# A change to a kernel

A Trainium2 kernel in Tile. Each change is traced through the code before it is run; then its result is given, and at the end why.

## The inputs

From the reference program:

~~~python
D_MODEL = 1024
BATCH = 1
SEQ = 1024
DEPTH = 1
N_META = 16
S5_WIDTH = D_MODEL // 2
S5_GROUP = 16
S5_GROUPS = S5_WIDTH // S5_GROUP
S5_STATE = 64
N_HEADS = D_MODEL // 128
HEAD_DIM = 64
V_DIM = 2 * HEAD_DIM
ATTN_WIDTH = N_HEADS * V_DIM
QK_WIDTH = N_HEADS * 2 * HEAD_DIM
REL_BUCKETS = 32
REL_MAX_DIST = 128
Q_BLOCK = 128
D_FF = 4 * D_MODEL
EPS = 1e-6
OFF_U = 0
OFF_Q = OFF_U + S5_WIDTH
OFF_K = OFF_Q + QK_WIDTH
OFF_V = OFF_K + QK_WIDTH
OFF_GS = OFF_V + ATTN_WIDTH
OFF_GA = OFF_GS + D_MODEL
IN_COLS = OFF_GA + D_MODEL
kernel_name = "hybrid_s5_diffattn_gated_encoder"
~~~

The reference program's inputs, by name, type and shape:

~~~text
x: float32 [1, 1024, 1024]
meta_tokens: float32 [16, 1024]
rel_bias_table: float32 [32, 8]
norm_mix: float32 [1, 1024]
w_in: float32 [1, 1024, 5632]
s5_lambda_re: float32 [1, 2, 32, 64]
s5_lambda_im: float32 [1, 2, 32, 64]
s5_log_step: float32 [1, 2, 32]
s5_b_re: float32 [1, 2, 32, 64, 16]
s5_b_im: float32 [1, 2, 32, 64, 16]
s5_c_re: float32 [1, 2, 32, 16, 64]
s5_c_im: float32 [1, 2, 32, 16, 64]
s5_d: float32 [1, 512]
w_glu_a: float32 [1, 512, 1024]
w_glu_b: float32 [1, 512, 1024]
q_norm: float32 [1, 64]
k_norm: float32 [1, 64]
lambda_q1: float32 [1, 64]
lambda_k1: float32 [1, 64]
lambda_q2: float32 [1, 64]
lambda_k2: float32 [1, 64]
attn_subln: float32 [1, 128]
w_attn_out: float32 [1, 1024, 1024]
w_o: float32 [1, 1024, 1024]
norm_ff: float32 [1, 1024]
w_ff1: float32 [1, 1024, 4096]
w_ff2: float32 [1, 4096, 1024]
~~~

## The kernel

This version passes the check below. Parts that the changes do not touch are left out, as marked.

~~~python
import math
from contextlib import ExitStack
import concourse.bass as bass
import concourse.tile as tile
from concourse import mybir
from concourse._compat import with_exitstack
from concourse.masks import make_identity
F32 = mybir.dt.float32
F32R = mybir.dt.float32r
I32 = mybir.dt.int32
AF = mybir.ActivationFunctionType
ALU = mybir.AluOpType
AX = mybir.AxisListType
PSUM = bass.MemoryType.PSUM
DRAM = bass.MemoryType.DRAM
NM = 16
S = 1024
L = NM + S
D = 1024
KD = D // 128
H = 8
EPS = 1e-6
NT = S // 128
SG = 32
NJ = L // 8
OFF_U, OFF_Q, OFF_K, OFF_V, OFF_GS, OFF_GA = 0, 512, 1536, 2560, 3584, 4608
NREL = 2064
LAM_INIT = 0.8 - 0.6 * math.exp(-0.3 * 0)
def _ins(ap, pos, n):
    dims = [list(v) for v in ap.ap]
    dims.insert(pos, [0, n])
    return bass.AP(ap.tensor, ap.offset, dims)
def _rev(ap, dim=-1):
    dims = [list(v) for v in ap.ap]
    st, n = dims[dim]
    dims[dim] = [-st, n]
    return bass.AP(ap.tensor, ap.offset + st * (n - 1), dims)
def _f(ap):
    return ap.bitcast(F32)
@with_exitstack
def tile_hybrid_encoder(ctx, tc, A, out, dbg=None, stop=None):
    nc = tc.nc
    dbg = dbg or {}
    ctx.enter_context(tc.manual_schedule())
    cst = ctx.enter_context(tc.tile_pool(name="cst", bufs=1))
    wp = ctx.enter_context(tc.tile_pool(name="wp", bufs=2))
    dr = ctx.enter_context(tc.tile_pool(name="dr", bufs=1, space=DRAM))
    def dram(name, shape):
        return dr.tile(shape, F32, tag=name, name=name)
    qd = dram("qd", [H, 2, 128, S])
    kd = dram("kd", [H, 2, 128, L])
    vhd = dram("vhd", [L, D])
    vld = dram("vld", [L, D])
    gd = dram("gd", [2, D, S])
    ud = dram("ud", [512, 8, NJ])
    yd = dram("yd", [SG, 128, 128])
    td = dram("td", [H, NREL])
    gyd = dram("gyd", [D, S])
    od = dram("od", [H, 128, S])
    idn = cst.tile([128, 128], F32, tag="idn", name="idn")
    make_identity(nc, idn)
    V = nc.vector
    def mul(o, a, b):
        V.tensor_tensor(out=o, in0=a, in1=b, op=ALU.mult)
    def split(hi, lo, src, eng=None):
        nc.scalar.copy(hi, src)
        (eng or nc.vector).tensor_tensor(out=lo, in0=src, in1=_f(hi), op=ALU.subtract)
    def mm3(o, l, r, start, stop):
        nc.tensor.matmul(o, l[0], r[0], start=start, stop=False)
        nc.tensor.matmul(o, l[1], r[0], start=False, stop=False)
        nc.tensor.matmul(o, l[0], r[1], start=False, stop=stop)
    def rsqrt(pool, m, shape, name, iters=3):
        y = pool.tile(shape, F32, tag=name + "y", name=name + "y")
        a = pool.tile(shape, F32, tag=name + "a", name=name + "a")
        nc.vector.tensor_scalar(out=y.bitcast(I32), in0=m.bitcast(I32), scalar1=-0.5, scalar2=float(0x5F3759DF),
                                op0=ALU.mult, op1=ALU.add)
        for _ in range(iters):
            nc.vector.tensor_tensor(out=a, in0=y, in1=y, op=ALU.mult)
            nc.vector.scalar_tensor_tensor(out=a, in0=a, scalar=-0.5, in1=m, op0=ALU.mult, op1=ALU.mult)
            nc.vector.scalar_tensor_tensor(out=y, in0=a, scalar=1.5, in1=y, op0=ALU.add, op1=ALU.mult)
        return y
    def exact_exp(pool, o, x, shape, name):
        k = pool.tile(shape, F32, tag="ee_k", name=name + "k")
        r = pool.tile(shape, F32, tag="ee_r", name=name + "r")
        p = pool.tile(shape, F32, tag="ee_p", name=name + "p")
        ti = pool.tile(shape, I32, tag="ee_i", name=name + "i")
        v = nc.vector
        v.tensor_scalar(out=r, in0=x, scalar1=-87.0, scalar2=88.0, op0=ALU.max, op1=ALU.min)
        v.tensor_scalar(out=k, in0=r, scalar1=1.0 / math.log(2.0), scalar2=12582912.0, op0=ALU.mult, op1=ALU.add)
        v.tensor_scalar(out=k, in0=k, scalar1=-12582912.0, scalar2=None, op0=ALU.add)
        v.scalar_tensor_tensor(out=r, in0=k, scalar=-0.693359375, in1=r, op0=ALU.mult, op1=ALU.add)
        v.scalar_tensor_tensor(out=r, in0=k, scalar=2.12194440e-4, in1=r, op0=ALU.mult, op1=ALU.add)
# ... lines 93 to 98 left out
    def weave(main, *sides):
        total = sum(w for w, _ in main)
        done = [0] * len(sides)
        t = 0.0
        for w, fn in main:
            fn()
            t += w
            for i, s in enumerate(sides):
                while done[i] < len(s) and done[i] + 1 <= len(s) * t / total + 1e-9:
                    s[done[i]]()
                    done[i] += 1
        for i, s in enumerate(sides):
            for fn in s[done[i]:]:
                fn()
    def steps_of(gen, n):
        return [lambda: next(gen, None) for _ in range(n)]
    wviews = []
    wtile = {}
    def add_w(*views):
        wviews.append(views)
        return len(wviews) - 1
    def w_dma(i, h):
        if i < len(wviews):
            raw = wp.tile([128, 1024], F32, tag="raw", name=f"raw{i}_{h}")
            v = wviews[i][h]
            nc.sync.dma_start(raw.rearrange("p (a b) -> p a b", a=v.shape[1]), v)
            wtile[i, h] = raw
    def w_hi_part(i, h):
        if i < len(wviews):
            if h == 0:
                wtile[i] = (wp.tile([128, 2, 1024], F32R, tag="wh", name=f"wh{i}"),
                            wp.tile([128, 2, 1024], F32R, tag="wl", name=f"wl{i}"))
            nc.scalar.copy(wtile[i][0][:, h], wtile[i, h])
    def w_lo_part(i, h, eng):
        if i < len(wviews):
            hi, lo = wtile[i]
            eng.tensor_tensor(out=lo[:, h], in0=wtile.pop((i, h)), in1=_f(hi[:, h]), op=ALU.subtract)
    def w_split(i, h, eng=None):
        w_hi_part(i, h)
        w_lo_part(i, h, eng or nc.vector)
    def w_next(i, h):
        w_split(i + 1, h)
        w_dma(i + 2, h)
    def unit(i, steps):
        n = len(steps)
        at_ = {max(1, n // 6): 0, max(2, n // 2): 1}
        outl = []
        for j, (w, fn) in enumerate(steps):
            outl.append((w, fn))
            if j + 1 in at_:
                outl.append((0.0, lambda h=at_[j + 1]: w_next(i, h)))
        return outl
    def w8(i, k, c0, n):
        return [z[:, k // 4, 256 * (k % 4) + c0:256 * (k % 4) + c0 + n] for z in wtile[i]]
    def cols(w, c0):
        v = w[:, c0:c0 + 256].rearrange("(h k p) n -> h p k n", h=2, p=128)
        return add_w(v[0], v[1])
    w_in = A["w_in"][0]
    U_V = [cols(w_in, OFF_V + 256 * u) for u in range(2)]
    U_U = [cols(w_in, OFF_U + 256 * u) for u in range(2)]
    U_V += [cols(w_in, OFF_V + 256 * u) for u in range(2, 4)]
    U_G = [cols(w_in, OFF_GS + 256 * u) for u in range(7)]
    U_K, U_Q = [], []
    for u in range(4):
        U_K.append(cols(w_in, OFF_K + 256 * u))
        U_Q.append(cols(w_in, OFF_Q + 256 * u))
    U_G.append(cols(w_in, OFF_GS + 256 * 7))
    U_Y = []
    for u in range(4):
        U_Y.append(add_w(*[A[x_][0][:, 256 * u:256 * u + 256].rearrange("(k p) n -> p k n", p=128)
                           for x_ in ("w_glu_a", "w_glu_b")]))
    U_A = [cols(A["w_attn_out"][0], 256 * u) for u in range(4)]
    U_O = [[cols(A["w_o"][0], 256 * u) for u in range(4)] for _ in range(2)]
    U_1, U_2 = {}, {}
    def add_ff2(f):
        v = A["w_ff2"][0][256 * f:256 * f + 256, :].rearrange("(k p) n -> k p n", p=128)
        U_2[f] = add_w(*[v[k].rearrange("p (a n) -> p a n", a=1) for k in range(2)])
# ... lines 176 to 181 left out
    hp = pa.enter_context(tc.tile_pool(name="hp", bufs=1))
    vg = pa.enter_context(tc.tile_pool(name="vg", bufs=2))
    hnh = hp.tile([128, KD, L], F32R, tag="hnh", name="hnh")
    hnl = hp.tile([128, KD, L], F32R, tag="hnl", name="hnl")
    PP = {}
    def psum(**bufs):
        if "c" in PP:
            PP["c"].close()
        PP["c"] = ExitStack()
        PP["p"] = PP["c"].enter_context(tc.tile_pool(name="ppa", bufs=1, space=PSUM))
        PP["n"] = bufs
    def pst(shape, tag, name):
        return PP["p"].tile(shape, F32, tag=tag, name=name, bufs=PP["n"][tag])
    def acc_tile(shape, name):
        return pst(shape, "acc", name)
    psum(acc=3, tp=2, sm=1)
    def tok_group(i, c0):
        ps = acc_tile([128, 256], "ps")
        for k in range(KD):
            mm3(ps, (hnh[:, k, c0:c0 + 128], hnl[:, k, c0:c0 + 128]), w8(i, k, 0, 256), k == 0, k == KD - 1)
        return ps
    def chan_group(i, c, t0, n):
        ps = acc_tile([128, n], "ps")
        for k in range(KD):
            mm3(ps, w8(i, k, 128 * c, 128), (hnh[:, k, t0:t0 + n], hnl[:, k, t0:t0 + n]), k == 0, k == KD - 1)
        return ps
    def v_steps(u):
        def step(t):
            c0 = NM + 128 * t if t < NT else 0
            P = 128 if t < NT else NM
            ps = tok_group(U_V[u], c0)
            vh = vg.tile([128, 256], F32R, tag="vh", name="vh")
            vl = vg.tile([128, 256], F32R, tag="vl", name="vl")
            split(vh[:P], vl[:P], ps[:P])
            nc.scalar.dma_start(vhd[c0:c0 + P, 256 * u:256 * u + 256], _f(vh[:P]))
            nc.scalar.dma_start(vld[c0:c0 + P, 256 * u:256 * u + 256], _f(vl[:P]))
        return [(2.6, lambda t=t: step(t)) for t in range(NT + 1)]
    def gate_steps(u):
        def step(c, t):
            n0 = 256 * u + 128 * c
            ps = chan_group(U_G[u], c, NM + 512 * t, 512)
            gt = vg.tile([128, 512], F32, tag="gt", name="gt")
            nc.scalar.activation(gt, ps, AF.Tanh, scale=0.5)
            nc.scalar.dma_start(gd[n0 // D, n0 % D:n0 % D + 128, 512 * t:512 * t + 512], gt)
        return [(5.1, lambda c=c, t=t: step(c, t)) for c in range(2) for t in range(2)]
    def u_steps(u):
        ut = {}
        def step(c, t0, n):
            if t0 == 0:
                ut[c] = prm.tile([128, 8, NJ], F32, tag="ut", name="ut", bufs=1)
            ps = chan_group(U_U[u], c, t0, n)
            nc.scalar.copy(ut[c][:, :, t0 // 8:(t0 + n) // 8], ps.rearrange("p (j t) -> p t j", t=8))
            if t0 + n == L:
                nc.scalar.dma_start(ud[256 * u + 128 * c:256 * u + 128 * c + 128], ut[c])
        return [(3.6, lambda c=c, t0=t0, n=n: step(c, t0, n)) for c in range(2)
                for t0, n in ((0, 344), (344, 352), (696, 344))]
    KEEP = ("pgr", "pgi", "phr", "phi", "bt1", "bt2", "ct1", "ct2", "e2", "rho", "dd")
    def pt(name, shape=(128, 64), tag=None):
        return (s5p if name in KEEP else prm).tile(list(shape), F32, tag=tag or name, name=name)
    def s5_params(P):
        nats = {}
        for nm_, src in (("lr", "s5_lambda_re"), ("li", "s5_lambda_im")):
            nats[nm_] = pt(nm_ + "n", (64, 2, 64))
            for h in range(2):
                nc.sync.dma_start(nats[nm_][:, h], A[src][0].rearrange("r g p -> (r g) p"))
        ls = pt("ls")
        nc.sync.dma_start(ls, A["s5_log_step"].rearrange("o r g -> o (r g)").to_broadcast([128, 64]))
        yield
        l1, l2 = pt("l1", (128, 64, 16)), pt("l2", (128, 64, 16))
        for h in range(2):
            o = slice(64 * h, 64 * h + 64)
            nc.sync.dma_start(l1[o], A["s5_b_im" if h else "s5_b_re"][0].rearrange("r g p c -> p (r g) c"))
            nc.sync.dma_start(l2[o], A["s5_b_re" if h else "s5_b_im"][0].rearrange("r g p c -> p (r g) c"))
# ... lines 255 to 259 left out
        yield
        for nm_ in ("lr", "li"):
            nat = nats[nm_]
            tp = pst([128, 64], "sm", "tp" + nm_)
            nc.tensor.transpose(tp, nat.rearrange("g h p -> g (h p)"), idn[0:64, 0:64])
            P[nm_] = pt(nm_)
            nc.scalar.copy(P[nm_], tp)
        lr, li = P["lr"], P["li"]
        dt, al, th, mag = pt("dt"), pt("al"), pt("th"), pt("mag")
# ... lines 269 to 276 left out
        V.tensor_scalar(out=kk, in0=th, scalar1=1.0 / (2 * math.pi), scalar2=12582912.0, op0=ALU.mult, op1=ALU.add)
        V.tensor_scalar(out=kk, in0=kk, scalar1=-12582912.0, scalar2=None, op0=ALU.add)
        r0 = rr[:, 0]
        V.scalar_tensor_tensor(out=r0, in0=kk, scalar=-6.28125, in1=th, op0=ALU.mult, op1=ALU.add)
        V.scalar_tensor_tensor(out=r0, in0=kk, scalar=-1.9340515136718750e-3, in1=r0, op0=ALU.mult, op1=ALU.add)
        V.scalar_tensor_tensor(out=r0, in0=kk, scalar=-1.2556659146e-6, in1=r0, op0=ALU.mult, op1=ALU.add)
        V.tensor_scalar(out=r0, in0=r0, scalar1=-3.1415925, scalar2=3.1415925, op0=ALU.max, op1=ALU.min)
        V.tensor_scalar(out=rr[:, 1], in0=r0, scalar1=0.5, scalar2=None, op0=ALU.mult)
        sn = pt("sn", (128, 2, 64))
        nc.scalar.activation(sn, rr, AF.Sin)
# ... lines 287 to 308 left out
        for nm_, src in (("r", pr), ("i", pi)):
# ... lines 310 to 339 left out
        G = nc.gpsimd
# ... lines 341 to 365 left out
            def even(ap):
                return ap[o].rearrange("p (r g e) -> p r g e", r=2, e=2)[:, :, :, gp]
# ... lines 368 to 398 left out
    GB = 4
    def s5_tile(tag, shape, b, bufs=1):
        return s5.tile(shape, F32, tag=tag, name=f"{tag}{b}", bufs=bufs)
    def s5_mats(P, b, which):
        g0 = GB * b
        G = nc.gpsimd
        tm = s5_tile("tm", [128, GB, 8, 16], b)
        o = P[which, b] = s5_tile(which, [128, 2, GB, 128], b)
        xr, xi, m1, m2 = [P[z] for z in (("gr", "gi", "b1", "b2") if which == "Gm" else ("hr", "hi", "c1", "c2"))]
        for d in range(2):
            c = slice(32 * d + g0, 32 * d + g0 + GB)
            o4 = o[:, d].rearrange("p g (t c) -> p g t c", t=8)
            G.tensor_tensor(out=o4, in0=_ins(xr[:, c, :], 3, 16), in1=_ins(m1[:, c, :], 2, 8), op=ALU.mult)
            G.tensor_tensor(out=tm, in0=_ins(xi[:, c, :], 3, 16), in1=_ins(m2[:, c, :], 2, 8), op=ALU.mult)
            G.tensor_tensor(out=o4, in0=o4, in1=tm, op=ALU.add)
    def s5_load(P, b):
        U = P["U", b] = s5_tile("U", [128, GB, NJ], b, 2)
        for t in range(8):
            nc.sync.dma_start(U[16 * t:16 * t + 16],
                              ud[64 * b:64 * b + 64, t, :].rearrange("(g c) j -> c g j", c=16))
    def s5_table(P, b):
        TC, TS = s5_tile("TC", [128, 2, 2, NJ], b), s5_tile("TS", [128, 2, 2, NJ], b)
# ... lines 421 to 439 left out
    def s5_batch(P, b):
        g0 = GB * b
        def tl(tag, shape, bufs=1):
            return s5_tile(tag, shape, b, bufs)
# ... lines 444 to 457 left out
        GT = tl("GT", [128, 2, GB, 128])
        for d in range(2):
            ps = pst([128, GB, 128], "sm", "pg")
            for g in range(GB):
                nc.tensor.transpose(ps[:, g], Gm[:, d, g], idn)
            nc.scalar.copy(GT[:, d], ps)
        V.tensor_tensor(out=kt[:, :, 112:128], in0=kt[:, :, 112:128], in1=P["dd"][:, g0:g0 + GB], op=ALU.add)
        if b + 1 < 8:
            s5_mats(P, b + 1, "Gm")
        yield
        M = tl("M", [128, GB, 128])
# ... lines 469 to 471 left out
        for gp in range(2):
            for d in range(2):
                ps = pst([128, 2, NJ], "sm", "px")
                for pr_ in range(2):
                    nc.tensor.matmul(ps[:, pr_], GT[:, d, 2 * pr_ + gp], U[:, 2 * pr_ + gp], start=True, stop=True)
                o = slice(64 * gp, 64 * gp + 64)
                nc.scalar.copy(Xr[o, d], ps[0:64])
                nc.scalar.copy(Xi[o, d], ps[64:128])
        yield
        TC, TS = P["T", b]
# ... lines 482 to 491 left out
        V.tensor_tensor(out=fl(Xi), in0=fl(Xi), in1=fl(Xr), op=ALU.subtract)
        for src, dst in ((t5, Rr), (Xi, Ri)):
            for pr_ in range(2):
                for d in range(2):
                    rho = P["rho"][:, d, 2 * b + pr_:2 * b + pr_ + 1].to_broadcast([128, NJ])
                    i_, o_ = src[:, d, pr_, :], dst[:, d, pr_, 0:NJ]
                    if d:
                        i_, o_ = _rev(i_), _rev(o_)
                    V.tensor_tensor_scan(out=o_, data0=rho, data1=i_, initial=0.0, op0=ALU.mult, op1=ALU.add)
        yield
        MT = tl("MT", [128, GB, 128])
        ps = pst([128, GB, 128], "sm", "pm")
        for g in range(GB):
            nc.tensor.transpose(ps[:, g], M[:, g], idn)
        nc.scalar.copy(MT, ps)
        Sx = tl("Sx", [128, 2, GB, 128])
        for o, x1, t1_, x2, t2_, op in ((0, Rr, TC, Ri, TS, ALU.subtract), (64, Ri, TC, Rr, TS, ALU.add)):
            for d in range(2):
# ... lines 510 to 513 left out
                for gp in range(2):
                    oo = slice(64 * gp, 64 * gp + 64)
                    dst = Sx[o:o + 64, d].rearrange("p (r e) j -> p r e j", e=2)[:, :, gp, 0:n]
                    V.tensor_tensor(out=dst, in0=t5[oo, d, :, 0:n], in1=q4[oo, d, :, 0:n], op=op)
        V.memset(Sx[:, 1, :, 127:128], 0.0)
        yield
        if b + 1 < 8:
            s5_table(P, b + 1)
        yield
        py = pst([128, GB, 128], "sm", "py")
        for g in range(GB):
            nc.tensor.matmul(py[:, g], MT[:, g], U[:, g, 2:NJ], start=True, stop=False)
            nc.tensor.matmul(py[:, g], Hm[:, 0, g], Sx[:, 0, g], start=False, stop=False)
            nc.tensor.matmul(py[:, g], Hm[:, 1, g], Sx[:, 1, g], start=False, stop=True)
        yt = tl("yt", [128, GB, 128], 2)
        y2 = tl("y2", [128, GB, 128])
        nc.scalar.activation(y2, py, AF.Square)
        V.tensor_scalar(out=y2, in0=y2, scalar1=0.044715, scalar2=1.0, op0=ALU.mult, op1=ALU.add)
        mul(y2, y2, py)
        yield
        nc.scalar.activation(y2, y2, AF.Tanh, scale=math.sqrt(2.0 / math.pi))
        y2f, ytf, pyf = (z.rearrange("p g j -> p (g j)") for z in (y2, yt, py))
        V.scalar_tensor_tensor(out=ytf, in0=y2f, scalar=1.0, in1=pyf, op0=ALU.add, op1=ALU.mult)
        nc.sync.dma_start(yd[g0:g0 + GB].rearrange("g p j -> p g j"), yt)
        yield
    nlam = cst.tile([128, 1], F32, tag="nlam", name="nlam")
    sub = cst.tile([128, 1], F32, tag="sub", name="sub")
    def bias_and_lambda(bp):
        nc.sync.dma_start(sub, A["attn_subln"].rearrange("o p -> p o"))
        oh = bp.tile([32, NREL], F32, tag="oh", name="oh")
        tb = bp.tile([32, H], F32, tag="tb", name="tb")
        ts = bp.tile([H, NREL], F32, tag="ts", name="ts")
        nc.sync.dma_start(oh, A["onehot"])
        nc.sync.dma_start(tb, A["rel_bias_table"])
        lq = bp.tile([128, 2, 2, 64], F32, tag="lq", name="lq")
        for z, names in enumerate((("lambda_q1", "lambda_q2"), ("lambda_k1", "lambda_k2"))):
            for a, nm_ in enumerate(names):
                nc.sync.dma_start(lq[:, z, a], A[nm_].to_broadcast([128, 64]))
        yield
        V.tensor_scalar(out=sub, in0=sub, scalar1=1.0 - LAM_INIT, scalar2=None, op0=ALU.mult)
        for c in range(0, NREL, 512):
            n = min(512, NREL - c)
# ... lines 556 to 560 left out
        le = bp.tile([128, 2], F32, tag="le", name="le")
        mul(lq[:, 0], lq[:, 0], lq[:, 1])
        V.tensor_reduce(out=le, in_=lq[:, 0], axis=AX.X, op=ALU.add)
        ex = bp.tile([128, 2], F32, tag="ex", name="ex")
# ... lines 565 to 568 left out
    s5p = ps5.enter_context(tc.tile_pool(name="s5p", bufs=1))
    pxp = ExitStack()
    xp = pxp.enter_context(tc.tile_pool(name="xp", bufs=1))
    nmb = xp.tile([128, D], F32, tag="nmb", name="nmb")
    ms = xp.tile([128, NT + 1], F32, tag="ms", name="ms")
# ... lines 574 to 576 left out
    def x_dma(i):
        xs.append(xp.tile([128, D], F32, tag="xt", name="xt", bufs=NT + 1))
        nc.sync.dma_start(xs[i][:128 if i < NT else NM],
                          A["x"][0, 128 * i:128 * i + 128, :] if i < NT else A["meta_tokens"])
    def x_sq(i):
        P = 128 if i < NT else NM
        jk = xp.tile([128, D], F32, tag="jk", name="jk")
        nc.scalar.activation(jk[:P], xs[i][:P], AF.Square, accum_out=ms[:P, i:i + 1])
    def x_rs(a, b):
        V.tensor_scalar(out=ms[:, a:b], in0=ms[:, a:b], scalar1=1.0 / D, scalar2=EPS, op0=ALU.mult, op1=ALU.add)
        r_ = rsqrt(xp, ms[:, a:b], [128, b - a], f"xr{a}")
        for i in range(a, b):
            rx[i] = r_[:, i - a:i - a + 1]
    def x_norm(i):
        if i <= NT:
            P = 128 if i < NT else NM
            V.scalar_tensor_tensor(out=xs[i][:P], in0=xs[i][:P], scalar=rx[i][:P], in1=nmb[:P], op0=ALU.mult, op1=ALU.mult)
    def x_T(i):
        if i <= NT:
            P = 128 if i < NT else NM
            c0 = NM + 128 * i if i < NT else 0
            tp = pst([128, KD, 128], "tp", "tpx")
            for k in range(KD):
                nc.tensor.transpose(tp[:, k, :P], xs[i][:P, 128 * k:128 * k + 128], idn[:P, :P])
            split(hnh[:, :, c0:c0 + P], hnl[:, :, c0:c0 + P], tp[:, :, :P])
    gen_b = bias_and_lambda(xp)
    x_dma(0)
    nc.scalar.dma_start(nmb, A["norm_mix"].to_broadcast([128, D]))
    next(gen_b)
    w_dma(0, 0)
    w_dma(0, 1)
# ... lines 608 to 651 left out
    prm = pprm.enter_context(tc.tile_pool(name="prm", bufs=1))
# ... lines 653 to 665 left out
    s5 = ps5.enter_context(tc.tile_pool(name="s5", bufs=1))
# ... lines 667 to 670 left out
    for b in range(8):
        side.append(lambda b=b: P5.__setitem__(("gen", b), s5_batch(P5, b)))
        side += [lambda b=b: next(P5["gen", b], None) for _ in range(8)]
    main = unit(U_V[2], v_steps(2)) + unit(U_V[3], v_steps(3))
    for u in range(7):
# ... lines 676 to 680 left out
    kq = pkq.enter_context(tc.tile_pool(name="kq", bufs=2, side="right"))
    pqk = pa.enter_context(ExitStack())
    qk = pqk.enter_context(tc.tile_pool(name="qk", bufs=2))
    qk_w = qk.tile([128, 1], F32, tag="qw", name="qw", bufs=1)
    raws = {}
    kw = qk.tile([128, 1], F32, tag="kw", name="kw")
# ... lines 687 to 690 left out
    def qk_sums(u, is_k, t0, t1):
        raw, ms = raws[u, is_k]
        sq = qk.tile([128, 5, 256], F32, tag="sq", name="sq", bufs=1)[:, 0:t1 - t0]
        nc.scalar.activation(sq, raw[:, t0:t1, :], AF.Square)
        V.tensor_reduce(out=ms[:, 4 * t0:4 * t1], in_=sq.rearrange("p t (m d) -> p (t m) d", d=64), axis=AX.X, op=ALU.add)
    def qk_steps(u, is_k):
        nt = NT + 1 if is_k else NT
        def step(t):
            if t == 0:
                raws[u, is_k] = (qk.tile([128, NT + 1, 256], F32, tag="qraw", name="qraw"),
                                 qk.tile([128, 4 * (NT + 1)], F32, tag="ms", name="ms"))
            ps = tok_group((U_K if is_k else U_Q)[u], NM + 128 * t if t < NT else 0)
            nc.scalar.copy(raws[u, is_k][0][:, t, :], ps)
            if t == 3:
                qk_sums(u, is_k, 0, 4)
        return [(2.6, lambda t=t: step(t)) for t in range(nt)]
    def qk_post(u, is_k):
        nt = NT + 1 if is_k else NT
        qk_sums(u, is_k, 4, nt)
        raw, ms = raws.pop((u, is_k))
        ms = ms[:, 0:4 * nt]
        V.tensor_scalar(out=ms, in0=ms, scalar1=1.0 / 64, scalar2=EPS, op0=ALU.mult, op1=ALU.add)
# ... lines 713 to 718 left out
        for a in range(2):
# ... lines 720 to 724 left out
            if is_k:
                tm = pst([128, NM], "sm", "tm")
                nc.tensor.transpose(tm, raw[0:NM, NT, 128 * a:128 * a + 128], idn[0:NM, 0:NM])
            for b in range(2):
                hi, lo = [qk.tile([128, 512 + NM], F32, tag=z, name=z) for z in ("sth", "stl")]
                parts = [(tf[:, 512 * b:512 * b + 512], 0, 512)]
                if is_k and b == 0:
                    parts.append((tm, 512, NM))
                for src, c, w in parts:
                    oh, ol = hi[:, c:c + w], lo[:, c:c + w]
                    if is_k:
                        nc.scalar.activation(_rev(oh).bitcast(F32R), src, AF.Copy, scale=kw)
                        V.scalar_tensor_tensor(out=_rev(ol).bitcast(F32R), in0=src, scalar=kw, in1=_rev(oh),
                                               op0=ALU.mult, op1=ALU.subtract)
                    else:
                        nc.scalar.copy(oh.bitcast(F32R), src)
                        V.tensor_tensor(out=ol.bitcast(F32R), in0=src, in1=oh, op=ALU.subtract)
                dst = kd if is_k else qd
                c0 = 512 * (1 - b) if is_k else 512 * b
                n = 512 + (NM if len(parts) > 1 else 0)
                for z, t_ in enumerate((hi, lo)):
                    for m in range(2):
                        nc.scalar.dma_start(dst[2 * u + a, m, 64 * z:64 * z + 64, c0:c0 + n], t_[64 * m:64 * m + 64, 0:n])
        yield
    side = []
    for u in range(4):
        for is_k in (True, False):
            weave(unit((U_K if is_k else U_Q)[u], qk_steps(u, is_k)), side)
            side = steps_of(qk_post(u, is_k), 6)
    HT = {}
    def load_q(h, p):
        if h >= H:
            return
        c = slice(512 * p, 512 * p + 512)
        for m in range(2):
            qa, qb = [kq.tile([128, 512], F32R, tag=f"Q{z}{m}", name=f"Q{z}{m}", bufs=3) for z in range(2)]
            nc.sync.dma_start(_f(qa), qd[h, m, :, c])
            nc.sync.dma_start(_f(qb[0:64]), qd[h, m, 64:128, c])
            nc.sync.dma_start(_f(qb[64:128]), qd[h, m, 0:64, c])
            HT.setdefault(h, {})["Q", p, m] = qa, qb
    def load_head(h):
        if h >= H:
            return
        K = [kq.tile([128, L], F32R, tag=f"K{m}", name=f"K{m}_{h}") for m in range(2)]
        Tb = kq.tile([128, 896 + L], F32, tag="Tb", name=f"Tb{h}")
        load_q(h, 0)
        for m in range(2):
            nc.sync.dma_start(_f(K[m]), kd[h, m])
        tr = td[h, 0:1]
        nc.sync.dma_start(Tb, bass.AP(tr.tensor, tr.offset, [[1, 128], [1, 896 + L]]))
        HT[h].update(K=K, Tb=Tb, ss=kq.tile([128, NT], F32, tag="ss", name="ss", bufs=3),
                     rz=kq.tile([128, NT, 2], F32, tag="rz", name="rz", bufs=3))
    load_head(0)
    load_q(0, 1)
    weave(unit(U_G[7], gate_steps(7)), side)
    for nm_, t_ in (("qd", qd), ("kd", kd), ("vhd", vhd), ("vld", vld), ("gd", gd), ("ud", ud), ("yd", yd)):
        if nm_ in dbg:
            nc.sync.dma_start(dbg[nm_], t_)
    PP["c"].close()
    pa.close()
    if stop == "A":
        return
    pB = ctx.enter_context(ExitStack())
    yp = pB.enter_context(tc.tile_pool(name="yp", bufs=1))
    at = pB.enter_context(tc.tile_pool(name="at", bufs=2))
    ppb = pB.enter_context(tc.tile_pool(name="ppb", bufs=2, space=PSUM))
    wst = [yp.tile([128, 9 * 128], F32, tag=f"w{i}", name=f"w{i}") for i in range(2)]
    for w_ in wst:
        nc.gpsimd.memset(w_[:, 16:112], 0.0)
    vm = [[yp.tile([128, 128], F32R, tag=f"vm{i}{j}", name=f"vm{i}{j}") for j in range(2)] for i in range(2)]
    for i in range(2):
        for j in range(2):
            nc.gpsimd.memset(_f(vm[i][j]), 0.0)
    def atl(tag, shape, dt=F32, bufs=2):
        return at.tile(shape, dt, tag=tag, name=tag, bufs=bufs)
    def load_v(h):
        if h >= H:
            return
        VV = atl("VV", [128, NT, 2, 128], F32R)
        hc = slice(128 * h, 128 * h + 128)
        nc.sync.dma_start(_f(VV[:, :, 0]), vhd[NM:, hc].rearrange("(t p) e -> p t e", p=128))
        nc.sync.dma_start(_f(VV[:, :, 1]), vld[NM:, hc].rearrange("(t p) e -> p t e", p=128))
        vm1, vm2 = vm[h % 2]
        nc.sync.dma_start(_f(vm1[112:128]), vhd[0:NM, hc])
        nc.sync.dma_start(_f(vm1[0:NM]), vld[0:NM, hc])
        nc.sync.dma_start(_f(vm2[112:128]), vhd[0:NM, hc])
        HT[h].update(VV=VV)
    IT = {}
    CH = ((0, 352), (352, 344), (696, 344))
    def sc_mm(i, m, c):
        h, qt = divmod(i, NT)
        hd = HT[h]
        if i not in IT:
            st = atl("st", [128, 6], bufs=5)
            IT[i] = dict(mn=st[:, 0:2], Z=st[:, 2:4], cf=st[:, 4:6])
        c0, n = CH[c]
        ps = IT[i]["S", m, c] = ppb.tile([128, 352], F32, tag="S", name="S", bufs=4)
        qs = slice(128 * (qt % 4), 128 * (qt % 4) + 128)
        k = hd["K"][m][:, c0:c0 + n]
        qa, qb = hd["Q", qt // 4, m]
        nc.tensor.matmul(ps[:, 0:n], qa[:, qs], k, start=True, stop=False)
        nc.tensor.matmul(ps[:, 0:n], qb[:, qs], k, start=False, stop=True)
    def sc_tt(i, m, c):
        h, qt = divmod(i, NT)
        t = IT[i]
        if "E" not in t:
            t["E"] = atl("E", [128, 2, L])
        c0, n = CH[c]
        mn = t["mn"][:, m:m + 1]
        b0 = 128 * qt + c0
        V.tensor_tensor_reduce(out=t["E"][:, m, c0:c0 + n], in0=t.pop(("S", m, c))[:, 0:n],
                               in1=HT[h]["Tb"][:, b0:b0 + n], scale=1.0,
                               scalar=mn if c else 3.0e38, op0=ALU.add, op1=ALU.min, accum_out=mn)
    def ex_map(i, m):
        t = IT[i]
        nc.scalar.activation(t["E"][:, m], t["E"][:, m], AF.Exp, bias=t["mn"][:, m:m + 1], scale=-1.0,
                             accum_out=t["Z"][:, m:m + 1])
    def w_coef(i):
        t = IT[i]
        rz = HT[i // NT]["rz"][:, i % NT]
        V.reciprocal(rz, t["Z"])
        V.scalar_tensor_tensor(out=t["cf"][:, 0:1], in0=rz[:, 1:2], scalar=nlam, in1=t["Z"][:, 0:1],
                               op0=ALU.mult, op1=ALU.mult)
    def w_comb(i):
        t = IT[i]
        E, w = t.pop("E"), wst[i % 2]
        nc.gpsimd.tensor_scalar(out=E[:, 1], in0=E[:, 1], scalar1=t["cf"][:, 0:1], scalar2=0.0,
                                op0=ALU.mult, op1=ALU.add)
        nc.gpsimd.tensor_tensor(out=w[:, 112:], in0=_rev(E[:, 0]), in1=_rev(E[:, 1]), op=ALU.add)
        nc.gpsimd.tensor_copy(w[:, 0:NM], w[:, 112:128])
    def w_T(i, g):
        w = wst[i % 2]
        tp = ppb.tile([128, 3, 128], F32, tag="wt", name="wt")
        for j in range(3):
            nc.tensor.transpose(tp[:, j], w[:, 128 * (3 * g + j):128 * (3 * g + j) + 128], idn)
        IT[i]["tp", g] = tp
    def w_hi(i, g):
        th, tl_ = IT[i]["b", g] = [atl(z, [128, 3, 128], F32R, 5) for z in ("wth", "wtl")]
        nc.scalar.copy(th, IT[i]["tp", g])
    def w_lo(i, g):
        th, tl_ = IT[i]["b", g]
        V.tensor_tensor(out=tl_, in0=IT[i].pop(("tp", g)), in1=_f(th), op=ALU.subtract)
    def pv(i, g):
        h = i // NT
        t, hd = IT[i], HT[h]
        vm1, vm2 = vm[h % 2]
        if g == 0:
            t["o"] = ppb.tile([128, 2, 128], F32, tag="o", name="o", bufs=1)
        o = t["o"]
        oo = o.rearrange("p a b -> p (a b)")
        for b in (1, 2, 0) if g == 0 else range(3 * g, 3 * g + 3):
            th, tl_ = (z[:, b % 3] for z in t["b", g])
            if b == 0:
                nc.tensor.matmul(o[:, 0], th, vm1, start=False, stop=False)
                nc.tensor.matmul(o[:, 0], tl_, vm2, start=False, stop=False)
            else:
                vv = hd["VV"][:, b - 1]
                nc.tensor.matmul(oo, th, vv.rearrange("p a b -> p (a b)"), start=b == 1, stop=False)
                nc.tensor.matmul(o[:, 0], tl_, vv[:, 0], start=False, stop=b == 8)
    def o_copy(i):
        h, qt = divmod(i, NT)
        t, hd = IT[i], HT[h]
        if qt == 0:
            hd["osb"] = atl("osb", [128, NT, 128])
        nc.scalar.copy(hd["osb"][:, qt], t["o"][:, 0])
    def o_add(i):
        ob = HT[i // NT]["osb"][:, i % NT]
        V.tensor_tensor(out=ob, in0=ob, in1=IT.pop(i)["o"][:, 1], op=ALU.add)
    def o_sq(i):
        h, qt = divmod(i, NT)
        hd = HT[h]
        jk = atl("jk", [128, 128], bufs=1)
        nc.scalar.activation(jk, hd["osb"][:, qt], AF.Square, scale=hd["rz"][:, qt, 0:1], accum_out=hd["ss"][:, qt:qt + 1])
    def o_norm(h):
        hd = HT[h]
        ss, rz = hd["ss"], hd["rz"]
        y, a = atl("ory", [128, NT]), atl("ora", [128, NT])
        V.tensor_scalar(out=ss, in0=ss, scalar1=1.0 / 128, scalar2=EPS, op0=ALU.mult, op1=ALU.add)
        yield
# ... lines 904 to 916 left out
    def o_scale(h, c):
        osb, y = HT[h]["osb"], HT[h]["y"]
        for qt in (2 * c, 2 * c + 1):
            nc.scalar.mul(osb[:, qt], osb[:, qt], y[:, qt:qt + 1])
    def o_T(h, c):
        osb = HT[h]["osb"]
        tp = HT[h]["ot"] = ppb.tile([128, 256], F32, tag="wt", name="ot")
        for j in range(2):
            nc.tensor.transpose(tp[:, 128 * j:128 * j + 128], osb[:, 2 * c + j], idn)
    def o_st(h, c):
        ot = atl("ot", [128, 256])
        nc.scalar.activation(ot, HT[h].pop("ot"), AF.Copy, scale=sub)
        nc.scalar.dma_start(od[h, :, 256 * c:256 * c + 256], ot)
        if c == 3:
            HT.pop(h)
    yTh = yp.tile([128, 4, S], F32R, tag="yTh", name="yTh")
    yTl = yp.tile([128, 4, S], F32R, tag="yTl", name="yTl")
    def y_load(ct):
        yr = atl("osb", [128, 8, 128])
        for g in range(8):
            nc.sync.dma_start(yr[16 * g:16 * g + 16], yd[8 * ct + g].rearrange("(t c) j -> c t j", c=16))
        yield
        src = yr.rearrange("p t j -> p j t")
        hi = yTh[:, ct].rearrange("p (j t) -> p j t", t=8)
        lo = yTl[:, ct].rearrange("p (j t) -> p j t", t=8)
        nc.scalar.mul(hi, src, 0.5)
        V.scalar_tensor_tensor(out=lo, in0=src, scalar=0.5, in1=_f(hi), op0=ALU.mult, op1=ALU.subtract)
        yield
    GL = {}
    def glu_mm(u, c, t, z):
        n0 = 256 * u + 128 * c
        if z == 0:
            gt = atl("ggt", [128, 256])
            nc.sync.dma_start(gt, gd[0, n0:n0 + 128, 256 * t:256 * t + 256])
            GL["dst"] = gyd[n0:n0 + 128, 256 * t:256 * t + 256]
            GL["ps"], GL["gt"] = ppb.tile([128, 2, 256], F32, tag="f", name="f", bufs=1), gt
        ps = GL["ps"]
        GL["z"] = z
        for k in range(4):
            wv = [x_[:, z, 256 * k + 128 * c:256 * k + 128 * c + 128] for x_ in wtile[U_Y[u]]]
            mm3(ps[:, z], wv, (yTh[:, k, 256 * t:256 * t + 256], yTl[:, k, 256 * t:256 * t + 256]), k == 0, k == 3)
    def glu_tanh():
        if GL.get("z") == 1:
            GL["sg"] = atl("sg", [128, 256])
            nc.scalar.activation(GL["sg"], GL["ps"][:, 1], AF.Tanh, scale=0.5)
    def glu_post():
        if GL.get("z") == 1:
            sg = GL["sg"]
            V.scalar_tensor_tensor(out=sg, in0=sg, scalar=1.0, in1=GL["ps"][:, 0], op0=ALU.add, op1=ALU.mult)
            V.scalar_tensor_tensor(out=sg, in0=GL["gt"], scalar=1.0, in1=sg, op0=ALU.add, op1=ALU.mult)
            nc.sync.dma_start(GL["dst"], sg)
            GL["z"] = None
    fill = [(u, c, t, z) for u in range(4) for c in range(2) for t in range(4) for z in range(2)]
    fill.reverse()
    def glu_next():
        if fill:
            glu_mm(*fill.pop())
    def glu_w(part):
        n = 63 - len(fill)
        if n % 16 in (3, 9):
            i, h = U_Y[n // 16] + 1, (n % 16) // 9
            if part:
                w_lo_part(i, h, nc.gpsimd)
                w_dma(i + 1, h)
            else:
                w_hi_part(i, h)
    load_v(0)
    ys = [y_load(ct) for ct in range(4)]
    NI = NT * H
    norm = [iter(())]
    def quarter(f, j, q0):
        h, c = divmod(j - q0, NT)
        if c < 4 and h > 0:
            f(h - 1, c)
    STEPS = ("c11:1 PV0:3 whi:0 oT:1 C12:1 c02:1 hi2:3 c12:1 PV1:3 ot:1 wlo:1 lo2:3 "
             "C10:0 tanh:1 n:2 C00:0 exp0:1 n:0 c10:0 C01:0 C02:0 post:1 c00:0 n:1 n:0 PV2:3 T0:2 "
             "exp1:1 n:1 T1:2 hi0:2 coef:1 n:1 ocopy:3 lo0:2 ns:1 hi1:2 GLU:0 C11:0 oadd:3 lo1:2 c01:0 comb:1 osq:3 T2:2")
    ACTS = {"coef": w_coef, "comb": w_comb, "ocopy": o_copy, "oadd": o_add, "osq": o_sq}
# ... lines 995 to 999 left out
    for g in range(3):
        ACTS[f"T{g}"] = lambda i, g=g: w_T(i, g)
        ACTS[f"hi{g}"] = lambda i, g=g: w_hi(i, g)
        ACTS[f"lo{g}"] = lambda i, g=g: w_lo(i, g)
        ACTS[f"PV{g}"] = lambda i, g=g: pv(i, g)
    FREE = {"GLU": glu_next, "tanh": glu_tanh, "post": glu_post, "whi": lambda: glu_w(0), "wlo": lambda: glu_w(1)}
    QUARTER = {"ns": (o_scale, 5), "oT": (o_T, 6), "ot": (o_st, 6)}
    order = [(n, int(lag)) for n, lag in (z.split(":") for z in STEPS.split())]
    for j in range(NI + max(lag for _, lag in order)):
        h, qt = divmod(j, NT)
        if j < 4:
            next(ys[j])
            next(ys[j])
        for n, lag in order:
            if n in FREE:
                if j >= 4:
                    FREE[n]()
            elif n == "n":
                next(norm[0], None)
            elif n in QUARTER:
                f, q0 = QUARTER[n]
                quarter(f, j, q0)
            elif 0 <= j - lag < NI:
                ACTS[n](j - lag)
        if qt == 1 and h < H:
# ... lines 1025 to 1028 left out
            load_v(h + 1)
        if qt == 2 and h:
            norm[0] = o_norm(h - 1)
    for _ in norm[0]:
        pass
    for c in range(4):
        o_scale(H - 1, c)
        o_T(H - 1, c)
        o_st(H - 1, c)
        if fill:
            glu_next()
            glu_tanh()
            glu_post()
    for nm_, t_ in (("od", od), ("gyd", gyd)):
        if nm_ in dbg:
            nc.sync.dma_start(dbg[nm_], t_)
    pB.close()
    pkq.close()
    if stop == "B":
        return
    big = ctx.enter_context(tc.tile_pool(name="big", bufs=2))
    ppc = ctx.enter_context(tc.tile_pool(name="ppc", bufs=6, space=PSUM))
    def bigt(name, tag):
        return big.tile([128, 8, 512], F32R, tag=tag, name=name)
    pc = ExitStack()
    el = pc.enter_context(tc.tile_pool(name="el", bufs=2))
    op_ = pc.enter_context(tc.tile_pool(name="op", bufs=1))
    oT = [[bigt(f"oT0{z}", "T0") for z in range(2)],
          [op_.tile([128, 8, 512], F32R, tag=f"oT1{z}", name=f"oT1{z}") for z in range(2)]]
    def o_load(t, h):
        ro = el.tile([128, 2, 512], F32, tag="ro", name="ro", bufs=3)
        nc.sync.dma_start(ro, od[h:h + 2, :, 512 * t:512 * t + 512].rearrange("h p n -> p h n"))
        split(oT[t][0][:, h:h + 2], oT[t][1][:, h:h + 2], ro)
    for h in range(0, H, 2):
        o_load(0, h)
    mT = [[bigt(f"mT{t}{z}", f"T{t + 1}") for z in range(2)] for t in range(2)]
    GA = {}
    def c_load(nt, t):
        ga = el.tile([128, 512], F32, tag="ga", name="ga")
        gy = el.tile([128, 512], F32, tag="gy", name="gy")
        nc.sync.dma_start(ga, gd[1, 128 * nt:128 * nt + 128, 512 * t:512 * t + 512])
        nc.sync.dma_start(gy, gyd[128 * nt:128 * nt + 128, 512 * t:512 * t + 512])
        GA[nt, t] = ga, gy
    def c_step(u, c, t):
        nt = 2 * u + c
        c_load(nt, t)
        ps = ppc.tile([128, 512], F32, tag="acc", name="pc")
        for k in range(KD):
            mm3(ps, w8(U_A[u], k, 128 * c, 128), (oT[t][0][:, k], oT[t][1][:, k]), k == 0, k == KD - 1)
        ga, gy = GA.pop((nt, t))
        V.scalar_tensor_tensor(out=ga, in0=ga, scalar=1.0, in1=ps, op0=ALU.add, op1=ALU.mult)
        V.scalar_tensor_tensor(out=gy, in0=ga, scalar=2.0, in1=gy, op0=ALU.mult, op1=ALU.add)
        nc.scalar.mul(mT[t][0][:, nt], gy, 0.25)
        V.scalar_tensor_tensor(out=mT[t][1][:, nt], in0=gy, scalar=0.25, in1=_f(mT[t][0][:, nt]),
                               op0=ALU.mult, op1=ALU.subtract)
    main = []
# ... lines 1085 to 1090 left out
    hq = ctx.enter_context(tc.tile_pool(name="hq", bufs=1))
    hacc = hq.tile([128, NT, D], F32, tag="hacc", name="hacc")
    for i in range(NT):
        nc.sync.dma_start(hacc[:, i], A["x"][0, 128 * i:128 * i + 128])
    n2 = [None, None]
    fp = ctx.enter_context(tc.tile_pool(name="fp", bufs=2))
    pdp = ExitStack()
    dp = pdp.enter_context(tc.tile_pool(name="dp", bufs=1))
    nfb = dp.tile([128, D], F32, tag="nfb", name="nfb")
    nc.sync.dma_start(nfb, A["norm_ff"].to_broadcast([128, D]))
    def d_step(t, u, i):
        ps = ppc.tile([128, 256], F32, tag="acc", name="pd")
        j = slice(128 * (i - 4 * t), 128 * (i - 4 * t) + 128)
        for k in range(KD):
            mm3(ps, (mT[t][0][:, k, j], mT[t][1][:, k, j]), w8(U_O[t][u], k, 0, 256), k == 0, k == KD - 1)
        hs = hacc[:, i, 256 * u:256 * u + 256]
        V.tensor_tensor(out=hs, in0=hs, in1=ps, op=ALU.add)
    def n_norm(t, i):
        jk = dp.tile([128, D], F32, tag="jk", name="jk2", bufs=2)
        ms = dp.tile([128, 1], F32, tag="ms", name="ms2", bufs=2)
# ... lines 1111 to 1115 left out
        tp = ppc.tile([128, KD, 128], F32, tag="tp", name="tp2", bufs=1)
# ... lines 1117 to 1133 left out
    def f1_step(f, c, t):
        if f not in aT:
            a_ = bigt(f"a{f}", "T2")
            aT[f] = [a_[:, 4 * z:4 * z + 4].rearrange("p (c t) n -> p c (t n)", c=2) for z in range(2)]
        ps = ppc.tile([128, 512], F32, tag="acc", name="pe")
        for k in range(KD):
            mm3(ps, w8(U_1[f], k, 128 * c, 128), (n2[t][0][:, k], n2[t][1][:, k]), k == 0, k == KD - 1)
        r = fp.tile([128, 512], F32, tag="r", name="r")
        nc.scalar.activation(r, ps, AF.Relu)
        nc.gpsimd.tensor_tensor(out=r, in0=r, in1=r, op=ALU.mult)
        ts_ = slice(512 * t, 512 * t + 512)
        split(aT[f][0][:, c, ts_], aT[f][1][:, c, ts_], r)
    def f2_step(f, i, n):
        ps = ppc.tile([128, 512], F32, tag="acc", name="pf")
        j = slice(128 * i, 128 * i + 128)
        for k in range(2):
            mm3(ps, (aT[f][0][:, k, j], aT[f][1][:, k, j]), [z[:, k, 512 * n:512 * n + 512] for z in wtile[U_2[f]]],
                k == 0, k == 1)
        hs = hacc[:, i, 512 * n:512 * n + 512]
        V.tensor_tensor(out=hs, in0=hs, in1=ps, op=ALU.add)
        if f == 15 and n == 1:
            nc.sync.dma_start(out[0, 128 * i:128 * i + 128], hacc[:, i])
    def f1(f):
        return unit(U_1[f], [(5.1, lambda c=c, t=t: f1_step(f, c, t)) for t in range(2) for c in range(2)])
    def f2(f):
        return unit(U_2[f], [(1.3, lambda i=i, n=n: f2_step(f, i, n)) for i in range(NT) for n in range(2)])
# ... lines 1160 to 1166 left out
_INS = ["x", "meta_tokens", "rel_bias_table", "norm_mix", "w_in", "s5_lambda_re", "s5_lambda_im", "s5_log_step",
# ... lines 1168 to 1170 left out
_OUTS = [((1, S, D), "float32")]
def _rel_onehot():
    import numpy as np
    starts = [0, 1, 2, 3, 4, 5, 6, 7, 8, 12, 16, 23, 32, 46, 64, 91]
    rel = S - 1 - np.arange(NREL)
    n = np.abs(rel)
    b = np.searchsorted(np.asarray(starts), n, side="right") - 1 + 16 * (rel > 0)
    oh = np.zeros((32, NREL), np.float32)
    oh[b, np.arange(NREL)] = 1.0
    return oh
def kernel(**inputs):
# ... lines 1182 to 1190 left out
    for k, a in arrays.items():
        aps[k[3:-5]] = nc.dram_tensor(k, a.shape, mybir.dt.from_np(a.dtype), kind="ExternalInput").ap()
    shape, dtype = _OUTS[0]
    out = nc.dram_tensor("out_0_dram", shape, mybir.dt.from_np(_np.dtype(dtype)), kind="ExternalOutput").ap()
# ... lines 1195 to 1199 left out
~~~

## The check

Each version is built for the chip and then run in the instruction-level simulator with its race detector on. The run must end, and the outputs must be finite and agree with the reference within bounds. A version can fail by a data race, a semaphore race, a deadlock, NaN or inf, wrong values, a read of memory that it has not written, or a refusal by the build. The simulator fills memory that was never written with NaN and refuses most reads of bytes that still belong to an earlier tile. Tile gives a tile its slot at its first write; tiles of one tag take their slots in the order in which the code first writes them, while other ready work may be reordered; a deadlock over slots is found when the kernel is built.

## Change 1, to the kernel above

~~~diff
--- before.py
+++ after.py
@@ -49,11 +49,10 @@
         return dr.tile(shape, F32, tag=name, name=name)
     qd = dram("qd", [H, 2, 128, S])
     kd = dram("kd", [H, 2, 128, L])
-    vhd = dram("vhd", [L, D])
-    vld = dram("vld", [L, D])
+    vd = dram("vd", [2, L, D])
     gd = dram("gd", [2, D, S])
     ud = dram("ud", [512, 8, NJ])
-    yd = dram("yd", [SG, 128, 128])
+    yd = dram("yd", [4, 128, 8, 128])
     td = dram("td", [H, NREL])
     gyd = dram("gyd", [D, S])
     od = dram("od", [H, 128, S])
@@ -205,16 +204,20 @@
         for k in range(KD):
             mm3(ps, w8(i, k, 128 * c, 128), (hnh[:, k, t0:t0 + n], hnl[:, k, t0:t0 + n]), k == 0, k == KD - 1)
         return ps
+    held = []
+    def later(dst=None, src=None):
+        if held:
+            nc.scalar.dma_start(*held.pop())
+        if dst is not None:
+            held.append((dst, src))
     def v_steps(u):
         def step(t):
             c0 = NM + 128 * t if t < NT else 0
             P = 128 if t < NT else NM
             ps = tok_group(U_V[u], c0)
-            vh = vg.tile([128, 256], F32R, tag="vh", name="vh")
-            vl = vg.tile([128, 256], F32R, tag="vl", name="vl")
-            split(vh[:P], vl[:P], ps[:P])
-            nc.scalar.dma_start(vhd[c0:c0 + P, 256 * u:256 * u + 256], _f(vh[:P]))
-            nc.scalar.dma_start(vld[c0:c0 + P, 256 * u:256 * u + 256], _f(vl[:P]))
+            vv = vg.tile([128, 2, 256], F32R, tag="vv", name="vv", bufs=3)
+            split(vv[:P, 0], vv[:P, 1], ps[:P])
+            later(vd[:, c0:c0 + P, 256 * u:256 * u + 256].rearrange("z p n -> p z n"), _f(vv[:P]))
         return [(2.6, lambda t=t: step(t)) for t in range(NT + 1)]
     def gate_steps(u):
         def step(c, t):
@@ -534,7 +537,9 @@
         nc.scalar.activation(y2, y2, AF.Tanh, scale=math.sqrt(2.0 / math.pi))
         y2f, ytf, pyf = (z.rearrange("p g j -> p (g j)") for z in (y2, yt, py))
         V.scalar_tensor_tensor(out=ytf, in0=y2f, scalar=1.0, in1=pyf, op0=ALU.add, op1=ALU.mult)
-        nc.sync.dma_start(yd[g0:g0 + GB].rearrange("g p j -> p g j"), yt)
+        for g in range(GB):
+            gg = (g0 + g) % 8
+            nc.sync.dma_start(yd[g0 // 8, 16 * gg:16 * gg + 16].rearrange("c t j -> t c j"), yt[:, g])
         yield
     nlam = cst.tile([128, 1], F32, tag="nlam", name="nlam")
     sub = cst.tile([128, 1], F32, tag="sub", name="sub")
@@ -742,9 +747,8 @@
                 dst = kd if is_k else qd
                 c0 = 512 * (1 - b) if is_k else 512 * b
                 n = 512 + (NM if len(parts) > 1 else 0)
-                for z, t_ in enumerate((hi, lo)):
-                    for m in range(2):
-                        nc.scalar.dma_start(dst[2 * u + a, m, 64 * z:64 * z + 64, c0:c0 + n], t_[64 * m:64 * m + 64, 0:n])
+                later(dst[2 * u + a, 1, :, c0:c0 + n], lo[:, 0:n])
+                nc.scalar.dma_start(dst[2 * u + a, 0, :, c0:c0 + n], hi[:, 0:n])
         yield
     side = []
     for u in range(4):
@@ -758,9 +762,10 @@
         c = slice(512 * p, 512 * p + 512)
         for m in range(2):
             qa, qb = [kq.tile([128, 512], F32R, tag=f"Q{z}{m}", name=f"Q{z}{m}", bufs=3) for z in range(2)]
-            nc.sync.dma_start(_f(qa), qd[h, m, :, c])
-            nc.sync.dma_start(_f(qb[0:64]), qd[h, m, 64:128, c])
-            nc.sync.dma_start(_f(qb[64:128]), qd[h, m, 0:64, c])
+            d = slice(64 * m, 64 * m + 64)
+            nc.sync.dma_start(_f(qa), qd[h, :, d, c])
+            nc.sync.dma_start(_f(qb[0:64]), qd[h, 1, d, c])
+            nc.sync.dma_start(_f(qb[64:128]), qd[h, 0, d, c])
             HT.setdefault(h, {})["Q", p, m] = qa, qb
     def load_head(h):
         if h >= H:
@@ -769,7 +774,7 @@
         Tb = kq.tile([128, 896 + L], F32, tag="Tb", name=f"Tb{h}")
         load_q(h, 0)
         for m in range(2):
-            nc.sync.dma_start(_f(K[m]), kd[h, m])
+            nc.sync.dma_start(_f(K[m]), kd[h, :, 64 * m:64 * m + 64, :])
         tr = td[h, 0:1]
         nc.sync.dma_start(Tb, bass.AP(tr.tensor, tr.offset, [[1, 128], [1, 896 + L]]))
         HT[h].update(K=K, Tb=Tb, ss=kq.tile([128, NT], F32, tag="ss", name="ss", bufs=3),
@@ -777,7 +782,8 @@
     load_head(0)
     load_q(0, 1)
     weave(unit(U_G[7], gate_steps(7)), side)
-    for nm_, t_ in (("qd", qd), ("kd", kd), ("vhd", vhd), ("vld", vld), ("gd", gd), ("ud", ud), ("yd", yd)):
+    later()
+    for nm_, t_ in (("qd", qd), ("kd", kd), ("vd", vd), ("gd", gd), ("ud", ud), ("yd", yd)):
         if nm_ in dbg:
             nc.sync.dma_start(dbg[nm_], t_)
     PP["c"].close()
@@ -802,12 +808,12 @@
             return
         VV = atl("VV", [128, NT, 2, 128], F32R)
         hc = slice(128 * h, 128 * h + 128)
-        nc.sync.dma_start(_f(VV[:, :, 0]), vhd[NM:, hc].rearrange("(t p) e -> p t e", p=128))
-        nc.sync.dma_start(_f(VV[:, :, 1]), vld[NM:, hc].rearrange("(t p) e -> p t e", p=128))
+        for z in range(2):
+            nc.sync.dma_start(_f(VV[:, :, z]), vd[z, NM:, hc].rearrange("(t p) e -> p t e", p=128))
         vm1, vm2 = vm[h % 2]
-        nc.sync.dma_start(_f(vm1[112:128]), vhd[0:NM, hc])
-        nc.sync.dma_start(_f(vm1[0:NM]), vld[0:NM, hc])
-        nc.sync.dma_start(_f(vm2[112:128]), vhd[0:NM, hc])
+        nc.sync.dma_start(_f(vm1[112:128]), vd[0, 0:NM, hc])
+        nc.sync.dma_start(_f(vm1[0:NM]), vd[1, 0:NM, hc])
+        nc.sync.dma_start(_f(vm2[112:128]), vd[0, 0:NM, hc])
         HT[h].update(VV=VV)
     IT = {}
     CH = ((0, 352), (352, 344), (696, 344))
@@ -932,9 +938,8 @@
     yTh = yp.tile([128, 4, S], F32R, tag="yTh", name="yTh")
     yTl = yp.tile([128, 4, S], F32R, tag="yTl", name="yTl")
     def y_load(ct):
-        yr = atl("osb", [128, 8, 128])
-        for g in range(8):
-            nc.sync.dma_start(yr[16 * g:16 * g + 16], yd[8 * ct + g].rearrange("(t c) j -> c t j", c=16))
+        yr = atl("yr", [128, 8, 128], bufs=1)
+        nc.sync.dma_start(yr, yd[ct])
         yield
         src = yr.rearrange("p t j -> p j t")
         hi = yTh[:, ct].rearrange("p (j t) -> p j t", t=8)
@@ -1007,12 +1012,13 @@
     order = [(n, int(lag)) for n, lag in (z.split(":") for z in STEPS.split())]
     for j in range(NI + max(lag for _, lag in order)):
         h, qt = divmod(j, NT)
+        if 1 <= j < 5:
+            next(ys[j - 1])
         if j < 4:
-            next(ys[j])
             next(ys[j])
         for n, lag in order:
             if n in FREE:
-                if j >= 4:
+                if j >= 5:
                     FREE[n]()
             elif n == "n":
                 next(norm[0], None)
@@ -1035,10 +1041,9 @@
         o_scale(H - 1, c)
         o_T(H - 1, c)
         o_st(H - 1, c)
-        if fill:
-            glu_next()
-            glu_tanh()
-            glu_post()
+        glu_tanh()
+        glu_post()
+        glu_next()
     for nm_, t_ in (("od", od), ("gyd", gyd)):
         if nm_ in dbg:
             nc.sync.dma_start(dbg[nm_], t_)
~~~

### Trace

1. The hunks, in order.
 - `vhd`, `vld` become `vd [2, L, D]`. `yd` goes from `[SG,128,128]` to `[4,128,8,128]`.
 - `held`/`later` is added: a one-deep delay of DMAs on the scalar queue.
 - `v_steps`: tags `vh`, `vl` (2 slots each) become tag `vv` (3 slots, `[128,2,256]`), with one DMA per step, delayed.
 - `s5_batch`: one store of `yt` becomes four, one per group.
 - `qk_post`: four stores become two, `lo` delayed. `qd`/`kd` axis 1 now means hi/lo and axis 2 holds 64*m+d.
 - `load_q`, `load_head`: reads follow that layout.
 - `later()` flushes after the last `weave` of phase A. The dbg names follow.
 - `load_v` reads `vd`.
 - `y_load`: new tag `yr`, 1 slot, one DMA instead of eight into `osb`.
 - Main loop: the second half of each `y_load` runs one trip later, and FREE starts at j = 5.
 - Tail: tanh and post come before `glu_next`, without `if fill`.

2. `vd` contents. Step t writes `vd[:, c0:c0+P, 256u:256u+256]` viewed as [P,2,256] from `vv[:P]`, also [P,2,256]. z=0 is hi and z=1 is lo. For t=0..7, c0 = 16, 144, ..., 912 with P=128; for t=8, c0=0 and P=16. Rows 0 to 1039 are covered for u=0..3. `load_v` puts z=0 and z=1 where vhd and vld went. vm1 rows 112:128 take hi, rows 0:16 take lo, and vm2 takes hi, as before.

3. Can the delayed store starve a `vv` slot? Step 0 writes slot 0 and holds DMA0. Step 1 writes slot 1 and issues DMA0. Step 2 writes slot 2 and issues DMA1. Step 3 needs slot 0, whose only DMA was issued in step 1. In general tile n needs tile n-3, whose DMA was issued in step n-2, ahead of the scalar copy that writes tile n. No instruction waits on a later one of its own queue.

4. The last `vv` (u=3, t=8) stays held until the first `later` in `qk_post`. Its pool `vg` belongs to `pa`, and `pa.close()` comes after `later()`. The AP was captured before the pop, and no further `vv` tile is made. The source stays live.

5. `lo` in `qk_post`: tag `stl` has 2 slots. Pass k writes lo k, then `later(...)` issues DMA k-1 and holds k. lo k needs the slot of lo k-2, whose DMA went out in pass k-1. This also holds across generators, since the next `qk_post` continues the same chain. `hi` is stored at once. The DMA reads `lo[:, 0:n]`: n=512 is filled by one part, and n=528 (K, b=0) by parts 0:512 and 512:528. Nothing unwritten is read. For K, b=0 stores columns 512:1040 and b=1 stores 0:512, which covers all of L.

6. Does a load run before a held store of its own rows? `load_head(0)` and `load_q(0, 1)` are traced before `weave(unit(U_G[7]...), side)`. At that point qk_post(0,·) to qk_post(3,True) have run, and the held item is a K store of head 7. Head 0's last lo store left the queue when head 1's lo was passed in. Later heads are loaded after `later()`, so each load has its writes earlier in the trace and Tile can order them.

7. Index agreement for q/k. Old: axis m, rows 64z+d. New: axis z, rows 64m+d, taken straight from `hi[:, 0:n]` and `lo[:, 0:n]`, whose rows are 64m+d. `kd[h, :, 64*m:64*m+64, :]` runs z, d, column: 64 hi rows, then 64 lo rows, as K[m] had. `qa` is `qd[h, :, d, c]`: hi, then lo. `qb[0:64]` takes z=1 (lo) and `qb[64:128]` takes z=0 (hi), matching the old halves. `d` is m's slice in each trip.

8. The K and qa loads pair a DRAM view [2,64,n] with an SBUF tile [128,n]. Do the element streams agree? Counts are 2·64·1040 = 128·1040 and 2·64·512 = 128·512, in the same row-major order. The SBUF side steps partitions in dim 0 only, which meets the Trainium skill's DMA rule on an SBUF pattern's later dims. Its rule for k (largest k up to 16 dividing both slowest dims) gives k=2, a speed cost only; the completion increment is still 16. Whether the builder wants equal shapes is not visible in the printed lines, so this remains a risk and not a finding.

9. `yd`. For b=0, g0=0: gg=0..3, ct 0. For b=3, g0=12: ct = 1, gg=4..7. For b=7, g0=28: ct 3, gg=4..7. Every (ct, gg) is written once. Row p of `yt[:, g]` is 16t+c; the destination `yd[ct, 16gg:16gg+16]` as [t,c,j] sends it to [16gg+c, t, j]. The old reader built yr[16g+c, t, j] from row (t c) of group 8ct+g, so `yd[ct]` is exactly that tile. Here too the stream sizes agree (8·16·128 = 128·128), with the view question of step 8. Destination elements are named once each. `yt` keeps 2 slots, and its four readers are issued before the next batch.

10. `yr` with one slot. j=0: DMA for ct 0. j=1: `next(ys[0])` computes, then `next(ys[1])` loads ct 1. j=3: compute 2, load 3. j=4: compute 3, no load. Each reuse follows its readers in the trace, so there is no slot cycle. FREE starts at j=5, after yTh/yTl are complete in the trace. `osb` now serves only heads.

11. GLU count. The largest lag is 3, so j runs 0..66, and FREE from 5 gives 62 calls: items 0..61. Item 61 has z=1 and is issued at j=66 after that trip's tanh and post. Tail c=0: tanh, post for 61, then item 62 (z=0, new `gt` and `f`). c=1: z=0, so both guards skip; item 63. c=2: tanh, post for 63, and `fill` is empty. c=3: z is None. All 32 results are stored, and tag `f` with one slot is reused only after the post's read.

12. Weight feed. `glu_w` sees n = 63 - len(fill). On the first trip n=-1, and -1 % 16 = 15, so nothing happens. Trip 66 sees n=60, so n=51 and n=57, which prepare U_A[0], are both reached. The relative order to `glu_mm` is unchanged. Every trigger survives the shift.

13. Space in phase B, bytes per partition.
 - cst 576 as printed; wp 8192+32768 = 40960.
 - kq: Q 24576, K 16640, Tb 15488, ss/rz 288 = 56992.
 - yp: 9216+2048+32768 = 44032.
 - at: VV 16384, st 160, E 16640, wth/wtl 15360, osb 8192, jk 512, ory/ora 128, ot/ggt/sg 6144, yr 4096 = 67616.
 The sum is 210176 against about 208 KiB (about 212,800), leaving about 2,600. Hidden lines of `o_norm` could add a little.

14. Phase A with kq: `vg` goes from 8192 to 10240. With cst 576, wp 40960, hp 66560, kq 56992 and qk tiles of about 33568 (rsqrt included), the sum is near 208896, leaving about 3,900. The S5 stage's pools sit partly in hidden lines, so that total cannot be formed; its growth is 2048.

15. Weighing. No order, slot, layout or count fault was found. The riskiest new access is the K load `kd[h, :, 64*m:64*m+64, :]`: its values close on `later(dst[2 * u + a, 1, :, c0:c0 + n], lo[:, 0:n])` together with the hi store. What remains is acceptance of unequal DMA view shapes and the thin SBUF margin, both leading to a build refusal. The forecast is that the version passes.

Verdict before the run: it passes the check (chance of passing: 77 in 100).

### Result

The version passed the check.

## Why change 1 passed

A near version produced NaN or inf:

~~~text
NonfiniteError: gyd_72 has 32768 nan elements, 50%
~~~

From that version to this one:

~~~diff
--- before.py
+++ after.py
@@ -1042,8 +1042,7 @@
         o_T(H - 1, c)
         o_st(H - 1, c)
-        if fill:
-            glu_next()
-            glu_tanh()
-            glu_post()
+        glu_tanh()
+        glu_post()
+        glu_next()
     for nm_, t_ in (("od", od), ("gyd", gyd)):
         if nm_ in dbg:
~~~

The weakest place is the GLU tail. FREE now starts at `j >= 5`, so j = 5..66 gives 62 calls, items 0..61. `STEPS` puts `tanh` and `post` before `GLU`, so item 61 (u=3, c=1, t=2, z=1) is issued on the last trip with its post still due.

The tail of this version runs `glu_tanh()` and `glu_post()` before `glu_next()`. Item 61 is therefore stored before item 62 overwrites `GL["ps"]`, `GL["gt"]`, `GL["dst"]` and `GL["z"]`.

The near version called `glu_next()` first. Item 62 set z to 0, both guards skipped, and item 61's result was never stored. Its destination is `gyd[896:1024, 512:768]`, 128 x 256 = 32768 elements. `c_load(7, 1)` reads 128 x 512 = 65536, so half are unwritten, which matches the message's "32768 nan elements, 50%". That this load is the one named is likely; the message gives only `gyd_72`.

The deciding rule comes from the code: the one-entry `GL` state must be posted before the next item replaces it. The checker's NaN fill exposes the miss. With the former start at `j >= 4`, 63 calls ended on item 62 (z=0), so nothing was pending and the old tail order was safe.

On a chip. No chip run of this version is shown, and a pass in the simulator leaves that open.

The trace in hindsight. The forecast was right. Step 11 decided it: 62 calls, item 61 pending after j = 66, tail posting it before item 62, then item 63 posted at c=2. It names the very item that the near version lost.

The sums 210176 and 208896 bytes recount correctly.

The result settles step 8's doubt: the builder takes the [2,64,n] DRAM views beside [128,n] tiles, and likewise the `yd` views of step 9. It also settles that the SBUF totals of steps 13 and 14 fit; both rested on partly hidden pools (`o_norm`, `qk_post` and the S5 stage). Step 6 assumed that the partly hidden `qk_post` finishes within its six steps.

To carry over. When the first trip of a software-pipelined filler moves, recount its calls to see which item is pending at loop exit, and check that the tail finishes that item before the next one overwrites the shared state.
